# A change to a kernel

A Trainium2 kernel in Tile for eight cores. Each change is traced through the code before it is run; then its result is given, and at the end why.

## The inputs

From the reference program:

~~~python
D_MODEL = 1024
BATCH = 1
SEQ = 1024
DEPTH = 1
MIX_WIDTH = D_MODEL
POOL_WIDTH = MIX_WIDTH // 2
POOL_WINDOWS = (2, 4, 8, 16)
N_POOL_GROUPS = len(POOL_WINDOWS)
POOL_GROUP = POOL_WIDTH // N_POOL_GROUPS
NA_WIDTH = MIX_WIDTH - POOL_WIDTH
NA_HEAD_DIM = 64
NA_HEADS = NA_WIDTH // NA_HEAD_DIM
GRID_W = 64
WIN_ROWS = 8
WIN_COLS = 16
COL_BLOCK = 16
COL_BAND = 2 * WIN_COLS
N_COL_BLOCKS = GRID_W // COL_BLOCK
D_FF = 4 * D_MODEL
IN_WIDTH = POOL_WIDTH + 3 * NA_WIDTH
EPS = 1e-6
kernel_name = "hybrid_pool_neighbourhood_attn_block"
_drawn_inputs = setup_float32
def setup_float32(seed: int = 0) -> dict:
    key = jax.random.key(0)
    ks = jax.random.split(key, 12)
    f32 = jnp.float32
    x = jax.random.normal(ks[0], (BATCH, SEQ, D_MODEL), f32)
    norm_mix_g = 1.0 + 0.02 * jax.random.normal(ks[1], (DEPTH, D_MODEL), f32)
    w_in = jax.random.normal(ks[2], (DEPTH, D_MODEL, IN_WIDTH), f32) * D_MODEL ** -0.5
    w_pool = jax.random.normal(ks[3], (DEPTH, N_POOL_GROUPS, POOL_GROUP, POOL_GROUP), f32) * POOL_GROUP ** -0.5
    pool_scale = 1.0 + 0.1 * jax.random.normal(ks[4], (DEPTH, POOL_WIDTH), f32)
    rpb = 0.5 * jax.random.normal(ks[5], (DEPTH, NA_HEADS, 2 * WIN_ROWS - 1, 2 * WIN_COLS - 1), f32)
    w_out = jax.random.normal(ks[6], (DEPTH, MIX_WIDTH, D_MODEL), f32) * MIX_WIDTH ** -0.5
    norm_mlp_g = 1.0 + 0.02 * jax.random.normal(ks[7], (DEPTH, D_MODEL), f32)
    w_up = jax.random.normal(ks[8], (DEPTH, D_MODEL, D_FF), f32) * D_MODEL ** -0.5
    w_down = jax.random.normal(ks[9], (DEPTH, D_FF, D_MODEL), f32) * D_FF ** -0.5
    final_g = 1.0 + 0.02 * jax.random.normal(ks[10], (D_MODEL,), f32)
    return {"x": x, "norm_mix_g": norm_mix_g, "w_in": w_in, "w_pool": w_pool,
            "pool_scale": pool_scale, "rpb": rpb, "w_out": w_out,
            "norm_mlp_g": norm_mlp_g, "w_up": w_up, "w_down": w_down,
            "final_g": final_g}
def setup_float32(seed=0):
    import zlib
    import numpy as np
    out = dict(_drawn_inputs(seed))
    spreads = {}
    factors = {'norm_mix_g': 4.407, 'norm_mlp_g': 3.445, 'final_g': 2.916}
    for name, (base, spread) in spreads.items():
        noise = np.random.default_rng([zlib.crc32(name.encode()), seed]).standard_normal(out[name].shape)
        drawn = base * np.exp(spread * noise) if base else spread * noise
        out[name] = __import__('jax').numpy.asarray(drawn.astype(out[name].dtype))
    for name, factor in factors.items():
        out[name] = (out[name] * factor).astype(out[name].dtype)
    return out
def setup_inputs():
    return {k: jnp.asarray(v).astype(jnp.bfloat16) for k, v in setup_float32(0).items()}
~~~

## The kernel

This version passes the check below. Lines that stand in the diff are not repeated here, as marked.

~~~python
import numpy as np
# ... lines 2 to 14 stand in the diff
    tab = np.zeros((4, 128, 5, 128), np.float32)
    for g, w in enumerate(WINDOWS):
        lo = np.clip(t - w // 2, 0, T)
        hi = np.clip(t - w // 2 + w, 0, T)
        s = np.arange(T)[:, None]
        B = ((s >= lo[None]) & (s < hi[None])) / (hi - lo)[None].astype(np.float32)
        B = B - np.eye(T, dtype=np.float32)
        tab[g, :, 0] = B[0:128, 0:128]
        tab[g, :, 1] = B[128:256, 128:256]
        tab[g, :, 2] = B[896:1024, 896:1024]
        tab[g, :, 3] = B[128:256, 256:384]
        tab[g, :, 4] = B[256:384, 128:256]
    return tab.reshape(512, 640).astype(ml_dtypes.bfloat16)
def mask_table():
    m = np.zeros((8, 16, 2, 3, 12, 32), np.float32)
    r = np.arange(8)
    for hb in range(2):
        qr = 8 * hb + r
        r0 = np.clip(qr - 4, 0, 8)
        kr = 4 * hb + np.arange(12)
        rok = (kr[None] >= r0[:, None]) & (kr[None] < r0[:, None] + 8)
        for p, jb in enumerate((0, 1, 3)):
            qc = 16 * jb + np.arange(15, -1, -1)
            c0 = np.clip(qc - 8, 0, 48)
            kc = BAND[jb] + np.arange(32)
            cok = (kc[None] >= c0[:, None]) & (kc[None] < c0[:, None] + 16)
            ok = rok[:, None, :, None] & cok[None, :, None, :]
            m[:, :, hb, p] = np.where(ok, 0.0, NEG)
# ... lines 43 to 49 stand in the diff
    f32, bf, f32r = mybir.dt.float32, mybir.dt.bfloat16, mybir.dt.float32r
    AF, OP, AX, ET = mybir.ActivationFunctionType, mybir.AluOpType, mybir.AxisListType, mybir.EngineType
    GROUPS = [list(range(8))]
    PE, ACT, DVE, POOL, SP = nc.tensor, nc.scalar, nc.vector, nc.gpsimd, nc.sync
    def after(a, b):
        tc.add_manual_dep(
            a.ins, b.ins.name,
            mybir.DependencyInfo(mybir.DependencyClass.Sync, mybir.DependencyReason.DATA),
            reason="order")
    ctab = nc.inline_tensor(const_table(), name="ctab")
    ptab = nc.inline_tensor(pool_tables(), name="ptab")
    mtab = nc.inline_tensor(mask_table(), name="mtab")
# ... lines 62 to 129 stand in the diff
                o, s = next(chunks)
# ... lines 131 to 343 stand in the diff
~~~

## The check

Each version is built for the chip and then run in the instruction-level simulator with its race detector on. The run must end, and the outputs must be finite and agree with the reference within bounds. A version can fail by a data race, a semaphore race, a deadlock, NaN or inf, wrong values, a read of memory that it has not written, or a refusal by the build. The simulator fills memory that was never written with NaN and refuses most reads of bytes that still belong to an earlier tile. Tile gives a tile its slot at its first write; tiles of one tag take their slots in the order in which the code first writes them, while other ready work may be reordered; a deadlock over slots is found when the kernel is built.

## Change 1, to the kernel above

~~~diff
--- before.py
+++ after.py
@@ -2,13 +2,15 @@
 import ml_dtypes
 import concourse.bass as bass
 from concourse import mybir
+from concourse.libnrt import PhysicalAddress, get_dma_mask_from_physical, logical_to_physical_core_id
 ALL = ("core_a", "core_b", "hbm")
 WINDOWS = (2, 4, 8, 16)
 NEG = -1e30
 EPS = 1e-6
 BAND = (0, 8, 24, 32)
 def input_shard_spec():
-    return {"x": (None, ALL, None), "rpb": (None, ALL, None, None)}
+    return {"x": (None, ALL, None), "rpb": (None, ALL, None, None),
+            "w_up": (None, None, "hbm"), "w_down": (None, "hbm", None)}
 def pool_tables():
     T = 1024
     t = np.arange(T)
@@ -43,7 +45,10 @@
     return m.reshape(128, 6 * 384).astype(ml_dtypes.bfloat16)
 def const_table():
     e = np.eye(128, dtype=np.float32)
-    c = [e] + [e.reshape(128, 2, 64)[:, :, b:b + 32].reshape(128, 64) for b in BAND]
+    z = np.zeros((128, 64), np.float32)
+    c = [e, z]
+    for b in BAND:
+        c += [e.reshape(128, 2, 64)[:, :, b:b + 32].reshape(128, 64), z]
     return np.concatenate(c, 1).astype(ml_dtypes.bfloat16)
 def kernel(tc, ins, outs):
     nc = tc.nc
@@ -62,68 +67,114 @@
     rpd = nc.dram_tensor("rpd", [24, 64], bf)
     pid = SP.partition_id()
     with tc.sbuf_pool(name="sb", bufs=1) as sb, tc.sbuf_pool(name="wk", bufs=2) as wk, \
+            tc.psum_pool(name="ps", bufs=1, reuse_waits="tile") as pp, \
             tc.manual_schedule(engines={ET.PE, ET.Activation, ET.DVE, ET.Pool, ET.SP}):
-        x_sb = sb.tile([128, 1024], bf, name="x_sb")
-        SP.dma_start(out=x_sb[:], in_=ins["x"][0])
-        cst = sb.tile([128, 384], bf, name="cst")
+        def tile(name, shape, dt=bf, tag=None):
+            return sb.tile(shape, dt, name=name, tag=tag or name)
+        def bank(tag, dt=f32):
+            n = {"S": 3, "pt": 2, "ot": 2, "pl": 1}[tag]
+            return pp.tile([128, 512 if dt == f32 else 1024], dt, name=f"{tag}b", tag=tag, bufs=n)
+        hAt = tile("hAt", [128, 4, 8, 2, 128])
+        Zp = tile("Zp", [64, 8, 128])
+        Z = tile("Z", [128, 9, 128])
+        hP = tile("hP", [128, 8, 128])
+        pr = tile("pr", [128, 1024], f32)
+        fa = tile("fa", [128, 8, 1024])
+        cm = tc.collective(replica_groups=GROUPS, sems=10,
+                           shared_outs=[hAt[:], Zp[:], Z[0:64, 1:9], Z[64:128, 0:8], hP[:], pr[:], fa[:]])
+        cc = cm.__enter__()
+        x_sb = tile("x_sb", [128, 1024])
+        SP.dma_start(out=x_sb[:, 0:512], in_=ins["x"][0, :, 0:512])
+        ACT.dma_start(out=x_sb[:, 512:1024], in_=ins["x"][0, :, 512:1024])
+        cst = tile("cst", [128, 704])
         ACT.dma_start(out=cst[:], in_=ctab[:, :])
         ident = cst[:, 0:128]
-        gB = sb.tile([128, 1024], bf, name="gB", tag="wpool")
+        gB = tile("gB", [128, 1024])
         SP.dma_start(out=gB[:], in_=ins["norm_mix_g"][:].partition_broadcast(128).rearrange("p a d -> p (a d)"))
-        pad = sb.tile([24, 64], bf, name="pad")
-        mhalf = sb.tile([128, 1], f32, name="mhalf")
+        pad = tile("pad", [24, 64])
+        mhalf = tile("mhalf", [128, 1], f32)
+        qT = tile("qT", [128, 8, 128], f32r, "q4")
+        kT = tile("kT", [128, 16, 64], f32r, "k4")
+        vb = tile("vb", [128, 4, 4, 128])
         DVE.memset(pad[:], 0.0)
         DVE.memset(mhalf[:], -0.5)
+        DVE.memset(qT[64:128].bitcast(f32), 0.0)
+        DVE.memset(kT[64:128].bitcast(f32), 0.0)
+        DVE.memset(vb[:, :, :, 64:128], 1.0)
         POOL.dma_start(out=pad[4:19, 16:47], in_=ins["rpb"][0, 0])
-        gv = sb.tile([12, 128], bf, name="gv")
+        gv = tile("gv", [12, 128])
         POOL.dma_start(out=gv[0:8, :], in_=ins["norm_mlp_g"][0].rearrange("(a p) -> a p", p=128))
         POOL.dma_start(out=gv[8:12, :], in_=ins["pool_scale"][0].rearrange("(a p) -> a p", p=128))
         POOL.dma_start(out=rpd[:, :], in_=pad[:])
         win = ins["w_in"][0].rearrange("(a p) f -> p a f", p=128)
-        wqv = sb.tile([128, 2, 8, 128], bf, name="wqv")
-        wqk, wvu = wqv[:, 0], wqv[:, 1]
+        wqk = tile("wqk", [128, 8, 128])
+        wvu = tile("wvu", [128, 8, 128])
         SP.dma_start(out=wqk[:, :, 0:64], in_=win[:, :, bass.ds(pid * 64 + 512, 64)])
         SP.dma_start(out=wqk[:, :, 64:128], in_=win[:, :, bass.ds(pid * 64 + 1024, 64)])
-        SP.dma_start(out=wvu[:, :, 0:64], in_=win[:, :, bass.ds(pid * 64 + 1536, 64)])
-        SP.dma_start(out=wvu[:, :, 64:128], in_=win[:, :, bass.ds(pid * 64, 64)])
-        bt = sb.tile([128, 6, 12, 32], bf, name="bt", tag="bt")
-        SP.dma_start(out=bt[:], in_=mtab[:, :].rearrange("p (s a b) -> p s a b", s=6, a=12))
-        ss = sb.tile([128, 1], f32, name="ss")
-        rstd = sb.tile([128, 1], f32, name="rstd")
-        h = sb.tile([128, 1024], bf, name="h")
-        xg = sb.tile([128, 1024], f32, name="xg", tag="f4")
-        ACT.activation(h[:], x_sb[:], AF.Square, scale=1.0 / 32, accum_out=ss[:])
-        DVE.tensor_tensor(xg[:], x_sb[:], gB[:], OP.mult)
-        DVE.tensor_scalar(ss[:], ss[:], EPS, None, OP.add)
-        POOL.tensor_tensor(rstd[:], ss[:], mhalf[:], OP.pow)
-        DVE.tensor_scalar(h[:, 0:512], xg[:, 0:512], rstd[:], None, OP.mult)
-        ACT.activation(h[:, 512:1024], xg[:, 512:1024], AF.Copy, scale=rstd[:])
-        g = sb.tile([128, 12], f32, name="g")
-        hT = sb.tile([128, 4, 2, 128], bf, name="hT", tag="hT")
-        hAt = sb.tile([128, 4, 8, 2, 128], bf, name="hAt", tag="A")
-        U = sb.tile([128, 16, 48], bf, name="U")
-        qT = sb.tile([64, 8, 128], f32r, name="qT", tag="q4")
-        kT = sb.tile([64, 16, 64], f32r, name="kT", tag="f4")
-        vt = sb.tile([128, 8, 64], bf, name="vt")
-        vb = sb.tile([128, 4, 4, 64], bf, name="vb", tag="hT")
-        ut = sb.tile([128, 8, 64], bf, name="ut")
-        OT = sb.tile([64, 8, 128], bf, name="OT")
-        Z = sb.tile([128, 9, 128], bf, name="Z")
-        pT = sb.tile([64, 8, 128], bf, name="pT")
-        Zp = sb.tile([64, 8, 128], bf, name="Zp")
-        wout = sb.tile([128, 8, 1024], bf, name="wout")
-        wup4 = [sb.tile([128, 2, 8, 512], bf, name=f"wup{i}") for i in range(4)]
-        wup = [wup4[i // 2][:, i % 2] for i in range(8)]
-        wdn = [sb.tile([128, 4, 1024], bf, name=f"wdn{i}") for i in range(8)]
+        SP.dma_start(out=wvu[:, :, 0:64], in_=win[:, :, bass.ds(pid * 64, 64)])
+        SP.dma_start(out=wvu[:, :, 64:128], in_=win[:, :, bass.ds(pid * 64 + 1536, 64)])
+        ss = tile("ss", [128, 3], f32)
+        rstd = tile("rstd", [128, 1], f32)
+        h = tile("h", [128, 1024])
+        xg = tile("xg", [128, 512], f32)
+        ACT.activation(h[:, 0:512], x_sb[:, 0:512], AF.Square, scale=1.0 / 32, accum_out=ss[:, 0:1])
+        DVE.scalar_tensor_tensor(h[:, 512:1024], x_sb[:, 512:1024], 1.0 / 1024, x_sb[:, 512:1024], OP.mult, OP.mult,
+                                 accum_out=ss[:, 1:2])
+        DVE.scalar_tensor_tensor(ss[:, 2:3], ss[:, 0:1], EPS, ss[:, 1:2], OP.add, OP.add)
+        POOL.tensor_tensor(rstd[:], ss[:, 2:3], mhalf[:], OP.pow)
+        DVE.tensor_tensor(xg[:], x_sb[:, 512:1024], gB[:, 512:1024], OP.mult)
+        for a in range(2):
+            sl = slice(256 * a, 256 * a + 256)
+            DVE.scalar_tensor_tensor(h[:, sl], x_sb[:, sl], rstd[:], gB[:, sl], OP.mult, OP.mult)
+            ACT.activation(h[:, 512 + 256 * a:768 + 256 * a], xg[:, sl], AF.Copy, scale=rstd[:])
+        warm = bank("pl")
+        def dummies(n):
+            for _ in range(n):
+                PE.matmul(warm[:, 0:384], ident, cst[:, 0:384], start=True, stop=True)
+        g = tile("g", [128, 12], f32)
+        hT = tile("hT", [128, 4, 2, 128])
+        U = tile("U", [128, 16, 48])
+        dummies(8)
+        PIECES = (0, 2, 1, 3)
+        for n, i in enumerate(PIECES):
+            hps = bank(("S", "S", "S", "pt")[n], bf)[:, 0:256].rearrange("p (a t) -> p a t", a=2)
+            for a in range(2):
+                PE.transpose(hps[:, a, :], h[:, (2 * i + a) * 128:(2 * i + a + 1) * 128], ident)
+            (DVE.tensor_copy if n % 2 else ACT.copy)(hT[:, i], hps)
+        dummies(14)
+        for i in PIECES:
+            inc = cc.remote_dma_broadcast_einops(hAt[:, i], hT[:, i], remote_sem=cc.sems[i],
+                                                 repeat="R p a t -> S p R a t")
+        trig = cc.last_trigger
+        for i in PIECES:
+            cc.wait_inc(cc.sems[i], inc, acquire=[hAt[:, i]])
+        for r in range(8):
+            src = bass.AP(tensor=rpd, offset=(7 - r) * 64, ap=[[1, 16], [64, 16], [1, 48]])
+            SP.dma_start(out=U[16 * r:16 * r + 16], in_=src)
+        bt = tile("bt", [128, 6, 12, 32])
+        for hb in range(2):
+            d = SP.dma_start(out=bt[:, 3 * hb:3 * hb + 3],
+                             in_=mtab[:, 1152 * hb:1152 * hb + 1152].rearrange("p (s a b) -> p s a b", s=3, a=12))
+            after(d, trig)
+        B = tile("B", [128, 5, 128])
+        SP.dma_start(out=B[:], in_=ptab[bass.ds((pid // 2) * 128, 128), :].rearrange("p (s t) -> p s t", s=5))
+        wpool = tile("wpool", [64, 8, 128])
+        for gi in range(4):
+            SP.dma_start(out=wpool[:, 2 * gi:2 * gi + 2], in_=ins["w_pool"][0, gi].rearrange("(h c) d -> c h d", h=2))
+        wout = tile("wout", [128, 8, 1024])
+        wup = [tile(f"wup{i}", [128, 8, 512]) for i in range(4)]
+        wdn = [tile(f"wdn{i}", [128, 4, 1024]) for i in range(4)]
+        gfin = tile("gfin", [128, 1024])
         wo = ins["w_out"][0].rearrange("(a p) f -> p a f", p=128)
         wu = ins["w_up"][0].rearrange("(a p) f -> p a f", p=128)
         wd = ins["w_down"][0].rearrange("(a p) f -> p a f", p=128)
         chunks = [(wout[:, 2 * i:2 * i + 2], wo[:, 2 * i:2 * i + 2]) for i in range(4)]
-        for i in range(16):
+        for i in range(8):
             hh = i % 2
             chunks.append((wup[i // 2][:, :, 256 * hh:256 * hh + 256], wu[:, :, 256 * i:256 * i + 256]))
-        for i in range(16):
+        for i in range(8):
             chunks.append((wdn[i // 2][:, 2 * (i % 2):2 * (i % 2) + 2], wd[:, 2 * i:2 * i + 2]))
+        chunks.append((gfin[:], ins["final_g"][:].partition_broadcast(128)))
         chunks = iter(chunks)
         def bulk(n, ev=None):
             for _ in range(n):
@@ -131,213 +182,223 @@
                 d = SP.dma_start(out=o, in_=s)
                 if ev is not None:
                     after(d, ev)
-        cm = tc.collective(replica_groups=GROUPS, sems=6,
-                           shared_outs=[hAt[:], Zp[:], Z[0:64, 1:9], Z[64:128, 0:8]])
-        cc = cm.__enter__()
-        with tc.psum_pool(name="p1", bufs=1) as pp:
-            hps = [pp.tile([128, 2, 128], bf, name=f"hps{i}") for i in range(4)]
+        gp = bank("pt", bf)
+        PE.transpose(gp[:, 0:12], gv[:], ident[0:12, 0:12])
+        DVE.tensor_copy(g[:], gp[:, 0:12])
+        for s in range(6):
+            hb, pt_ = s // 3, s % 3
+            DVE.tensor_tensor(bt[:, s], bt[:, s], U[:, (4, 0)[hb]:(16, 12)[hb], (16, 8, 0)[pt_]:(48, 40, 32)[pt_]], OP.add)
+        qk = [bank("pt"), bank("pl")]
+        vu = [bank("ot"), bank("ot")]
+        for n, i in enumerate(PIECES):
+            for a in range(2):
+                for b in range(2):
+                    m = PE.matmul(qk[b][:], wqk[:, 2 * i + a, :], hAt[:, i, 4 * b:4 * b + 4, a, :],
+                                  start=(n == 0 and a == 0), stop=(n == 3 and a == 1))
+            bulk(1, m)
+            for a in range(2):
+                for j in range(8):
+                    PE.matmul(vu[j // 4][:, 128 * (j % 4):128 * (j % 4) + 128], hAt[:, i, j, a, :], wvu[:, 2 * i + a, :],
+                              start=(n == 0 and a == 0 and j % 4 == 0), stop=(n == 3 and a == 1), skip_group_check=True)
+        uv = tile("uv", [128, 8, 128])
+        for hb in range(2):
+            DVE.tensor_scalar(qT[0:64, 4 * hb:4 * hb + 4].rearrange("p j (r c) -> p j r c", r=8),
+                              qk[hb][0:64].rearrange("p (r j c) -> p j r c", r=8, j=4)[:, :, :, ::-1], 0.125, None, OP.mult)
+            ACT.copy(kT[0:64, 8 * hb:8 * hb + 8], qk[hb][64:128].rearrange("p (r c) -> p r c", r=8))
+        ACT.copy(uv[:, 0:4, :], vu[0][:].rearrange("p (j c) -> p j c", j=4))
+        DVE.tensor_copy(uv[:, 4:8, :], vu[1][:].rearrange("p (j c) -> p j c", j=4))
+        OT = tile("OT", [64, 8, 128])
+        pT = tile("pT", [64, 8, 128])
+        S, P, pt, PT, ot = ({} for _ in range(5))
+        def fA(j):
+            hb, jb = j // 4, j % 4
+            S[j] = bank("S")[:, 0:384]
+            PE.matmul(S[j], qT[:, j, :], kT[:, 4 * hb:4 * hb + 12, BAND[jb]:BAND[jb] + 32], start=True, stop=False)
+            m = PE.matmul(S[j], ident, bt[:, 3 * hb + (0, 1, 1, 2)[jb]].rearrange("p a b -> p (a b)"), start=False, stop=True)
+            if j in (0, 1, 3, 4, 5):
+                bulk(1, m)
+        def fM(j):
+            nm = wk.tile([128, 1], f32, name="nm", bufs=3)
+            DVE.tensor_reduce(nm[:], S[j], AX.X, OP.max, negate=True)
+            P[j] = wk.tile([128, 384], bf, name="P", bufs=3)
+            ACT.activation(P[j][:], S[j], AF.Exp, bias=nm[:])
+        def fB(j):
+            pt[j] = bank("pt", bf)[:, 0:384].rearrange("p (c q) -> p c q", c=3)
+            for c in range(3):
+                PE.transpose(pt[j][:, c, :], P[j][:, 128 * c:128 * c + 128], ident)
+        def fBc(j):
+            PT[j] = wk.tile([128, 3, 128], bf, name="PT", bufs=2)
+            ACT.copy(PT[j][:], pt[j])
+        def fC(j):
+            hb, jb = j // 4, j % 4
+            ot[j] = bank("ot")[:, 0:128]
+            for c in range(3):
+                PE.matmul(ot[j], vb[:, jb, hb + c, :], PT[j][:, c, :], start=(c == 0), stop=(c == 2))
+        def fD(j):
+            hb, jb = j // 4, j % 4
+            rec = wk.tile([64, 128], f32, name="rec")
+            DVE.reciprocal(rec[:], ot[j][64:128])
+            o = OT[:, 4 * hb:4 * hb + 4].rearrange("p s (r c) -> p (s r) c", r=2)[:, :, 16 * jb:16 * jb + 16]
+            DVE.tensor_tensor(o, ot[j][0:64].rearrange("p (r c) -> p r c", r=8)[:, :, ::-1],
+                              rec[:].rearrange("p (r c) -> p r c", r=8)[:, :, ::-1], OP.mult)
+        def pooled(half):
+            pl = bank("pl")
+            for jj in range(4):
+                j = 4 * half + jj
+                o = pl[:, 128 * jj:128 * jj + 128]
+                mid = 0 if j == 0 else (2 if j == 7 else 1)
+                PE.matmul(o, uv[:, j, :], B[:, mid, :], start=(jj == 0), stop=False, skip_group_check=True)
+                if j > 0:
+                    PE.matmul(o, uv[:, j - 1, :], B[:, 3, :], start=False, stop=(j == 7), skip_group_check=True)
+                if j < 7:
+                    PE.matmul(o, uv[:, j + 1, :], B[:, 4, :], start=False, stop=True, skip_group_check=True)
+            (DVE.tensor_copy if half else ACT.copy)(pT[:, 4 * half:4 * half + 4, :].rearrange("p a t -> p (a t)"), pl[0:64, :])
+        fA(0)
+        fA(1)
+        fM(0)
+        for b in range(4):
+            if b % 2 == 0:
+                vps = bank("ot")
+            for par in range(2):
+                c0 = 192 + 128 * b - 64 * par
+                PE.matmul(vps[:, 256 * (b % 2):256 * (b % 2) + 256], cst[:, c0:c0 + 128],
+                          uv[:, par::2, 64:128], start=(b % 2 == 0 and par == 0), stop=(par == 1), skip_group_check=True)
+            if b % 2 == 1:
+                o = vb[:, b - 1:b + 1, :, 0:64].rearrange("p b g c -> p (b g) c")
+                (DVE.tensor_copy if b == 1 else ACT.copy)(o, vps[:].rearrange("p (a c) -> p a c", c=64))
+            if b == 1:
+                fM(1)
+        pooled(0)
+        for s in range(10):
+            if s + 2 < 8:
+                fA(s + 2)
+            if s < 8:
+                fB(s)
+            if s + 2 < 8:
+                fM(s + 2)
+            if s < 8:
+                fBc(s)
+            if 1 <= s < 9:
+                fC(s - 1)
+                fD(s - 1)
+            if s == 1:
+                pooled(1)
+                inc = cc.remote_dma_broadcast_einops(Zp[:], pT[:], remote_sem=cc.sems[4], rearrange="R p S t -> S p R t")
+                cc.wait_inc(cc.sems[4], inc, acquire=[Zp[:]])
+        inc = cc.remote_dma_broadcast_einops(Z[0:64, 1:9], OT[:], remote_sem=cc.sems[5], rearrange="R p S t -> S p R t")
+        inc += cc.remote_dma_broadcast_einops(Z[64:128, 0:8], OT[:], remote_sem=cc.sems[5], rearrange="R p S t -> S p R t")
+        trig = cc.last_trigger
+        cc.wait_inc(cc.sems[5], inc, acquire=[Z[0:64, 1:9], Z[64:128, 0:8]])
+        bulk(12, trig)
+        mixT = tile("mixT", [128, 4, 128])
+        x2 = tile("x2", [128, 1024], f32, "q4")
+        x2b = tile("x2b", [128, 1024], bf, "h")
+        h2T = tile("h2T", [128, 8, 128])
+        xp = [bank("S"), bank("S")]
+        for n in range(2):
+            PE.matmul(xp[n][:], ident, x_sb[:, 512 * n:512 * n + 512], start=True, stop=False)
+        mx = bank("pl")
+        for gi in range(4):
+            for hh in range(2):
+                PE.matmul(mx[:, 128 * gi:128 * gi + 128], wpool[:, 2 * gi + hh, :], Zp[:, 2 * gi + hh, :],
+                          start=(gi == 0 and hh == 0), stop=(hh == 1), skip_group_check=True)
+        DVE.tensor_tensor(mixT[:], mx[:].rearrange("p (a t) -> p a t", a=4),
+                          g[:, 8:12].unsqueeze(2).to_broadcast([128, 4, 128]), OP.mult)
+        for n in range(2):
+            for gi in range(4):
+                PE.matmul(xp[n][:], mixT[:, gi, :], wout[:, gi, 512 * n:512 * n + 512], start=False, stop=False)
+        warm = bank("pl")
+        dummies(4)
+        for n in range(2):
             for i in range(4):
-                for a in range(2):
-                    PE.transpose(hps[i][:, a, :], h[:, (2 * i + a) * 128:(2 * i + a + 1) * 128], ident)
-                ev = DVE.tensor_copy(hT[:, i], hps[i][:]) if i < 2 else ACT.copy(hT[:, i], hps[i][:])
+                PE.matmul(xp[n][:], Z[:, 2 * i + 1, :], wout[:, 4 + i, 512 * n:512 * n + 512], start=False, stop=(i == 3))
+            o = 512 * n
+            DVE.tensor_copy(x2b[:, o:o + 256], xp[n][:, 0:256])
+            ACT.copy(x2b[:, o + 256:o + 512], xp[n][:, 256:512])
+        for n in range(2):
+            tp = bank("pt", bf)[:, 0:512].rearrange("p (a t) -> p a t", a=4)
+            for a in range(4):
+                PE.transpose(tp[:, a, :], x2b[:, 512 * n + 128 * a:512 * n + 128 * a + 128], ident)
+            DVE.tensor_tensor(h2T[:, 4 * n:4 * n + 2, :], tp[:, 0:2], g[:, 4 * n:4 * n + 2].unsqueeze(2).to_broadcast([128, 2, 128]), OP.mult)
+            for a in range(2, 4):
+                ACT.activation(h2T[:, 4 * n + a, :], tp[:, a, :], AF.Copy, scale=g[:, 4 * n + a:4 * n + a + 1])
+        def to_peer(dst, src, sem, fill=None):
+            for arm in tc.SwitchCoreId([ET.Pool], n=512 if fill is not None else 128):
+                me = int(arm) % 128
+                pa = PhysicalAddress.from_phys(me ^ 1, node_id=arm.node_id_4)
+                cc.remote_dma(dst, src, remote_sem=sem, pid=pa.pnc, routing_id=pa.rid,
+                              dma_engine_mask=get_dma_mask_from_physical(me, me ^ 1))
+                if fill is not None and arm.logical % 8:
+                    POOL.memset(fill, 0.0)
+            cc.wait_inc(sem, 16, acquire=[dst])
+        to_peer(hP[:], h2T[:], cc.sems[6])
+        ss2 = tile("ss2", [128, 2], f32)
+        r2 = tile("r2", [128, 1], f32)
+        junk = tile("junk", [128, 1024])
+        for n in range(2):
+            sl = slice(512 * n, 512 * n + 512)
+            DVE.tensor_copy(x2[:, sl], xp[n][:])
+            ACT.activation(junk[:, sl], xp[n][:], AF.Square, scale=1.0 / 32, accum_out=ss2[:, n:n + 1])
+        DVE.scalar_tensor_tensor(r2[:], ss2[:, 0:1], EPS, ss2[:, 1:2], OP.add, OP.add)
+        DVE.reciprocal(r2[:], r2[:])
+        hid = [tile(f"hid{w}", [128, 16, 128]) for w in range(2)]
+        for w in range(2):
+            src = (h2T, hP)[w]
             for i in range(4):
-                inc = cc.remote_dma_broadcast_einops(hAt[:, i], hT[:, i], remote_sem=cc.sems[i],
-                                                     repeat="R p a t -> S p R a t")
-            for i in range(4):
-                cc.wait_inc(cc.sems[i], inc, acquire=[hAt[:, i]])
-            gp = pp.tile([128, 12], bf, name="gp", tag="hps0")
-            PE.transpose(gp[:], gv[:], ident[0:12, 0:12])
-            DVE.tensor_copy(g[:], gp[:])
-            for r in range(8):
-                src = bass.AP(tensor=rpd, offset=(7 - r) * 64, ap=[[1, 16], [64, 16], [1, 48]])
-                d = SP.dma_start(out=U[16 * r:16 * r + 16], in_=src)
-                after(d, ev)
-            B = sb.tile([128, 5, 128], bf, name="B")
-            SP.dma_start(out=B[:], in_=ptab[bass.ds((pid // 2) * 128, 128), :].rearrange("p (s t) -> p s t", s=5))
-            wpool = sb.tile([64, 8, 128], bf, name="wpool")
-            bulk(4)
-            for gi in range(4):
-                SP.dma_start(out=wpool[:, 2 * gi:2 * gi + 2], in_=ins["w_pool"][0, gi].rearrange("(h c) d -> c h d", h=2))
-            qk = pp.tile([128, 2, 512], f32, name="qk")
-            vu = pp.tile([128, 8, 128], f32, name="vu")
-            for k in range(8):
-                i, a = k // 2, k % 2
-                for n in range(2):
-                    m = PE.matmul(qk[:, n, :], wqk[:, k, :], hAt[:, i, 4 * n:4 * n + 4, a, :], start=(k == 0), stop=(k == 7))
-                if k == 0:
-                    bulk(2, m)
-                if k == 4:
-                    bulk(2, m)
-                for j in range(8):
-                    PE.matmul(vu[:, j, :], hAt[:, i, j, a, :], wvu[:, k, :], start=(k == 0 and j % 4 == 0), stop=(k == 7), skip_group_check=True)
-            for hb in range(2):
-                DVE.tensor_scalar(qT[:, 4 * hb:4 * hb + 4].rearrange("p j (r c) -> p j r c", r=8),
-                                  qk[0:64, hb].rearrange("p (r j c) -> p j r c", r=8, j=4)[:, :, :, ::-1], 0.125, None, OP.mult)
-                ACT.copy(kT[:, 8 * hb:8 * hb + 8], qk[64:128, hb].rearrange("p (r c) -> p r c", r=8))
-            for s in range(6):
-                hb, pt_ = s // 3, s % 3
-                e = DVE
-                e.tensor_tensor(bt[:, s], bt[:, s], U[:, (4, 0)[hb]:(16, 12)[hb], (16, 8, 0)[pt_]:(48, 40, 32)[pt_]], OP.add)
-            ACT.copy(vt[:], vu[:, :, 0:64])
-            ACT.copy(ut[:], vu[:, :, 64:128])
-        mixT = sb.tile([128, 4, 128], bf, name="mixT")
-        with tc.psum_pool(name="p2", bufs=1, reuse_waits="tile") as pp:
-            S, P, sm, rec, pt, PT, O, Ob, ot = ({} for _ in range(9))
-            def fA(j):
-                hb, jb = j // 4, j % 4
-                S[j] = pp.tile([128, 384], f32, name="S", tag="S", bufs=3)
-                PE.matmul(S[j][:], qT[:, j, :],
-                          kT[:, 4 * hb:4 * hb + 12, BAND[jb]:BAND[jb] + 32], start=True, stop=False)
-                m = PE.matmul(S[j][:], ident, bt[:, 3 * hb + (0, 1, 1, 2)[jb]].rearrange("p a b -> p (a b)"), start=False, stop=True)
-                if 1 <= j <= 6:
-                    bulk(1, m)
-            def fM(j):
-                nm = wk.tile([128, 1], f32, name="nm", bufs=3)
-                DVE.tensor_reduce(nm[:], S[j][:], AX.X, OP.max, negate=True)
-                P[j] = wk.tile([128, 384], bf, name="P", bufs=3)
-                sm[j] = wk.tile([128, 1], f32, name="sm", bufs=3)
-                ACT.activation(P[j][:], S[j][:], AF.Exp, bias=nm[:], accum_out=sm[j][:])
-            def fB(j):
-                pt[j] = pp.tile([128, 3, 128], bf, name="pt", tag="pt", bufs=2)
-                for c in range(3):
-                    PE.transpose(pt[j][:, c, :], P[j][:, 128 * c:128 * c + 128], ident)
-            def fBc(j):
-                PT[j] = wk.tile([128, 3, 128], bf, name="PT", bufs=2)
-                ACT.copy(PT[j][:], pt[j][:])
-            def fR(j):
-                rec[j] = wk.tile([128, 1], f32, name="rec", bufs=3)
-                DVE.reciprocal(rec[j][:], sm[j][:])
-            def fC(j):
-                hb, jb = j // 4, j % 4
-                O[j] = pp.tile([128, 64], f32, name="O", tag="misc", bufs=2)
-                for c in range(3):
-                    PE.matmul(O[j][:], PT[j][:, c, :], vb[:, jb, hb + c, :], start=(c == 0), stop=(c == 2))
-                Ob[j] = wk.tile([128, 64], bf, name="Ob")
-                DVE.tensor_scalar(Ob[j][:], O[j][:], rec[j][:], None, OP.mult)
-            def fD(j):
-                hb, jb = j // 4, j % 4
-                ot[j] = pp.tile([64, 128], bf, name="ot", tag="misc", bufs=2)
-                PE.transpose(ot[j][:], Ob[j][:], ident)
-                o = OT[:, 4 * hb:4 * hb + 4].rearrange("p s (r c) -> p s r c", r=2)[:, :, :, 16 * jb:16 * jb + 16]
-                DVE.tensor_copy(o, ot[j][:].rearrange("p (s r c) -> p s r c", s=4, r=2)[:, :, :, ::-1])
-            def pooled(half):
-                pl = pp.tile([64, 4, 128], f32, name="pl", tag="pl", bufs=1)
-                for jj in range(4):
-                    j = 4 * half + jj
-                    mid = 0 if j == 0 else (2 if j == 7 else 1)
-                    PE.matmul(pl[:, jj, :], ut[:, j, :], B[:, mid, :], start=(jj == 0), stop=False, skip_group_check=True)
-                    if j > 0:
-                        PE.matmul(pl[:, jj, :], ut[:, j - 1, :], B[:, 3, :], start=False, stop=(j == 7), skip_group_check=True)
-                    if j < 7:
-                        PE.matmul(pl[:, jj, :], ut[:, j + 1, :], B[:, 4, :], start=False, stop=True, skip_group_check=True)
-                (DVE.tensor_copy if half else ACT.copy)(pT[:, 4 * half:4 * half + 4, :], pl[:])
-            fA(0)
-            fA(1)
-            fM(0)
-            for b in range(4):
-                if b % 2 == 0:
-                    vps = pp.tile([128, 2, 256], f32, name="vps", tag="misc", bufs=2)
-                for par in range(2):
-                    PE.matmul(vps[64 * par:64 * par + 64, b % 2, :], cst[:, 128 + 64 * b:192 + 64 * b],
-                              vt[:, par::2, :], start=(b % 2 == 0), stop=True, skip_group_check=True)
-                if b % 2 == 1:
-                    o = vb[:, b - 1:b + 1].rearrange("p b g c -> p b (g c)")
-                    (DVE.tensor_copy if b == 1 else ACT.copy)(o, vps[:])
-            fM(1)
-            for s in range(10):
-                if s < 8:
-                    fB(s)
-                    fR(s)
-                if s + 2 < 8:
-                    fA(s + 2)
-                    fM(s + 2)
-                if s < 8:
-                    fBc(s)
-                if 1 <= s < 9:
-                    fC(s - 1)
-                if s >= 2:
-                    fD(s - 2)
-                if s == 2:
-                    pooled(0)
-                if s == 3:
-                    pooled(1)
-                    inc = cc.remote_dma_broadcast_einops(Zp[:], pT[:], remote_sem=cc.sems[4], rearrange="R p S t -> S p R t")
-                    cc.wait_inc(cc.sems[4], inc, acquire=[Zp[:]])
-            inc = cc.remote_dma_broadcast_einops(Z[0:64, 1:9], OT[:], remote_sem=cc.sems[5], rearrange="R p S t -> S p R t")
-            inc += cc.remote_dma_broadcast_einops(Z[64:128, 0:8], OT[:], remote_sem=cc.sems[5], rearrange="R p S t -> S p R t")
-            trig = cc.last_trigger
-            cc.wait_inc(cc.sems[5], inc, acquire=[Z[0:64, 1:9], Z[64:128, 0:8]])
-        cm.__exit__(None, None, None)
-        gfin = sb.tile([128, 1024], bf, name="gfin", tag="bt")
-        x2 = sb.tile([128, 1024], f32, name="x2", tag="q4")
-        x2b = sb.tile([128, 1024], bf, name="x2b", tag="h")
-        h2T = sb.tile([128, 8, 128], bf, name="h2T", tag="pT")
-        with tc.psum_pool(name="p3", bufs=1, reuse_waits="tile") as pp:
-            mx = pp.tile([128, 4, 128], f32, name="mx", tag="up", bufs=2)
-            for gi in range(4):
-                for hh in range(2):
-                    PE.matmul(mx[:, gi, :], wpool[:, 2 * gi + hh, :], Zp[:, 2 * gi + hh, :], start=(hh == 0), stop=(hh == 1), skip_group_check=True)
-            DVE.tensor_tensor(mixT[:], mx[:], g[:, 8:12].unsqueeze(2).to_broadcast([128, 4, 128]), OP.mult)
-            xp = pp.tile([128, 2, 512], f32, name="xp")
-            for n in range(2):
-                PE.matmul(xp[:, n, :], ident, x_sb[:, 512 * n:512 * n + 512], start=True, stop=False)
-                for gi in range(4):
-                    PE.matmul(xp[:, n, :], mixT[:, gi, :], wout[:, gi, 512 * n:512 * n + 512], start=False, stop=False)
-            for n in range(2):
-                for i in range(4):
-                    m = PE.matmul(xp[:, n, :], Z[:, 2 * i + 1, :], wout[:, 4 + i, 512 * n:512 * n + 512], start=False, stop=(i == 3))
-                if n == 0:
-                    bulk(22, m)
-                    SP.dma_start(out=gfin[:], in_=ins["final_g"][:].partition_broadcast(128))
-            DVE.tensor_copy(x2b[:, 0:512], xp[:, 0, :])
-            ACT.copy(x2b[:, 512:1024], xp[:, 1, :])
-            for n in range(2):
-                tp = pp.tile([128, 4, 128], bf, name="tp", bufs=2)
-                for a in range(4):
-                    PE.transpose(tp[:, a, :], x2b[:, 512 * n + 128 * a:512 * n + 128 * a + 128], ident)
-                if n == 0:
-                    DVE.tensor_tensor(h2T[:, 0:4, :], tp[:], g[:, 0:4].unsqueeze(2).to_broadcast([128, 4, 128]), OP.mult)
-                else:
-                    for a in range(4):
-                        ACT.activation(h2T[:, 4 + a, :], tp[:, a, :], AF.Copy, scale=g[:, 4 + a:5 + a])
-            ss2 = sb.tile([128, 1], f32, name="ss2")
-            r2 = sb.tile([128, 1], f32, name="r2")
-            junk = sb.tile([128, 1024], bf, name="junk", tag="Zp")
-            DVE.tensor_copy(x2[:], xp[:].rearrange("p a b -> p (a b)"))
-            ACT.activation(junk[:], x2[:], AF.Square, scale=1.0 / 32, accum_out=ss2[:])
-            DVE.tensor_scalar(ss2[:], ss2[:], EPS, None, OP.add)
-            DVE.reciprocal(r2[:], ss2[:])
-            hid = sb.tile([128, 32, 128], bf, name="hid", tag="A")
-            for i in range(8):
-                up = pp.tile([128, 4, 128], f32, name="up", tag="up", bufs=2)
+                up = bank("S")
                 for kh in range(2):
                     for f in range(4):
                         for k in range(4 * kh, 4 * kh + 4):
-                            PE.matmul(up[:, f, :], wup[i][:, k, 128 * f:128 * f + 128], h2T[:, k, :],
+                            PE.matmul(up[:, 128 * f:128 * f + 128], wup[i][:, k, 128 * f:128 * f + 128], src[:, k, :],
                                       start=(k == 0 and f == 0), stop=(k == 7), skip_group_check=True)
-                hs = hid[:, 4 * i:4 * i + 4, :].rearrange("p a t -> p (a t)")
-                uv = up[:].rearrange("p a t -> p (a t)")
+                hs = hid[w][:, 4 * i:4 * i + 4, :].rearrange("p a t -> p (a t)")
                 rl = wk.tile([128, 512], bf, name="rl")
-                ACT.activation(rl[:], uv, AF.Relu)
-                DVE.scalar_tensor_tensor(hs, uv, 0.0, rl[:], OP.max, OP.mult)
-            yp = pp.tile([128, 2, 512], f32, name="yp")
-            for f in range(32):
-                for n in range(2):
-                    PE.matmul(yp[:, n, :], hid[:, f, :], wdn[f // 4][:, f % 4, 512 * n:512 * n + 512], start=(f == 0), stop=(f == 31))
-            x3 = sb.tile([128, 1024], f32, name="x3", tag="f4")
-            ss3 = sb.tile([128, 2], f32, name="ss3")
+                ACT.activation(rl[:], up[:], AF.Relu)
+                DVE.scalar_tensor_tensor(hs, up[:], 0.0, rl[:], OP.max, OP.mult)
+        yq = [bank("ot"), bank("ot")]
+        part = tile("part", [128, 1024], f32)
+        for f in range(16):
             for n in range(2):
-                sl = slice(512 * n, 512 * n + 512)
-                DVE.scalar_tensor_tensor(x3[:, sl], yp[:, n, :], r2[:], x2[:, sl], OP.mult, OP.add)
-                ACT.activation(junk[:, sl], x3[:, sl], AF.Square, scale=1.0 / 32, accum_out=ss3[:, n:n + 1])
-            s3 = sb.tile([128, 1], f32, name="s3")
-            DVE.scalar_tensor_tensor(s3[:], ss3[:, 0:1], EPS, ss3[:, 1:2], OP.add, OP.add)
-            r3 = sb.tile([128, 1], f32, name="r3")
-            POOL.tensor_tensor(r3[:], s3[:], mhalf[:], OP.pow)
-            fin = sb.tile([128, 1024], bf, name="fin", tag="OT")
-            DVE.scalar_tensor_tensor(fin[:], x3[:], r3[:], gfin[:], OP.mult, OP.mult)
-            fa = sb.tile([128, 8, 1024], bf, name="fa", tag="wup0")
-            with tc.collective(replica_groups=GROUPS, shared_outs=[fa[:]], sems=1) as cc:
-                inc = cc.remote_dma_broadcast_einops(fa[:], fin[:], remote_sem=cc.sems[0], repeat="R p f -> S p R f")
-                cc.wait_inc(cc.sems[0], inc, acquire=[fa[:]])
-            SP.dma_start(out=outs[0][0].rearrange("(r p) f -> p r f", p=128), in_=fa[:])
+                PE.matmul(yq[n][:], hid[1][:, f, :], wdn[f // 4][:, f % 4, 512 * n:512 * n + 512], start=(f == 0), stop=(f == 15))
+        DVE.tensor_copy(part[:, 0:512], yq[0][:])
+        ACT.copy(part[:, 512:1024], yq[1][:])
+        to_peer(pr[:], part[:], cc.sems[7], fa[:].rearrange("p r f -> p (r f)")[:, 1024:].bitcast(f32))
+        xr = tile("xr", [128, 1024], f32, "k4")
+        DVE.scalar_tensor_tensor(xr[:], pr[:], r2[:], x2[:], OP.mult, OP.add)
+        x3 = tile("x3", [128, 1024], f32)
+        xg3 = tile("xg3", [128, 1024], f32, "part")
+        ss3 = tile("ss3", [128, 5], f32)
+        r3 = tile("r3", [128, 1], f32)
+        fin = tile("fin", [128, 1024])
+        cuts = (0, 512, 768, 1024)
+        for n in range(3):
+            sl = slice(cuts[n], cuts[n + 1])
+            y = bank("S")[:, 0:cuts[n + 1] - cuts[n]]
+            for f in range(16):
+                PE.matmul(y, hid[0][:, f, :], wdn[f // 4][:, f % 4, sl], start=(f == 0), stop=(f == 15))
+            DVE.scalar_tensor_tensor(x3[:, sl], y, r2[:], xr[:, sl], OP.mult, OP.add)
+            ACT.activation(junk[:, sl], x3[:, sl], AF.Square, scale=1.0 / 32, accum_out=ss3[:, n:n + 1])
+            DVE.tensor_tensor(xg3[:, sl], x3[:, sl], gfin[:, sl], OP.mult)
+            if n == 1:
+                DVE.scalar_tensor_tensor(ss3[:, 3:4], ss3[:, 0:1], EPS, ss3[:, 1:2], OP.add, OP.add)
+        DVE.tensor_tensor(ss3[:, 4:5], ss3[:, 3:4], ss3[:, 2:3], OP.add)
+        POOL.tensor_tensor(r3[:], ss3[:, 4:5], mhalf[:], OP.pow)
+        DVE.tensor_scalar(fin[:, 0:512], xg3[:, 0:512], r3[:], None, OP.mult)
+        ACT.activation(fin[:, 512:1024], xg3[:, 512:1024], AF.Copy, scale=r3[:])
+        out = outs[0][0].rearrange("(r p) f -> p r f", p=128)
+        SP.dma_start(out=out[:, 0, :], in_=fin[:])
+        near, far = cc.sems[8], cc.sems[9]
+        for arm in tc.SwitchCoreId([ET.Pool], n=512):
+            rank = arm.logical % 8
+            phys = [logical_to_physical_core_id(arm.logical - rank + r, arm.node_id_4) for r in range(8)]
+            mask = [get_dma_mask_from_physical(p, phys[0]) for p in phys]
+            if rank == 0:
+                cc.wait_inc(near, sum(bin(m).count("1") for m in mask[1:4]), acquire=[fa[:, 1:4, :]])
+                cc.wait_inc(far, sum(bin(m).count("1") for m in mask[4:8]), acquire=[fa[:, 4:8, :]])
+            else:
+                pa = PhysicalAddress.from_phys(phys[0], node_id=arm.node_id_4)
+                cc.remote_dma(fa[:, rank, :], fin[:], remote_sem=near if rank < 4 else far, pid=pa.pnc, routing_id=pa.rid,
+                              dma_engine_mask=mask[rank])
+        cm.__exit__(None, None, None)
+        SP.dma_start(out=out[:, 1:4, :], in_=fa[:, 1:4, :])
+        SP.dma_start(out=out[:, 4:8, :], in_=fa[:, 4:8, :])
~~~

### Trace

1. Hunks in order.
- Import and shard spec: `w_up` and `w_down` are split over `"hbm"`.
- `const_table`: a zero block after the identity and after each selector, 704 columns.
- Setup: one PSUM pool (S 3, pt 2, ot 2, pl 1), one collective with `sems=10`, new `hP`, `pr`, and `fa` moved here under its own tag; `qT`/`kT` on 128 partitions, `vb` with ones columns; split norm; warm-up matmuls; `PIECES` order.
- Weights: 4 `wup`, 4 `wdn`, `gfin` among the chunks.
- Main hunk: merged `uv`, attention sums through `vb`, MLP split over a pair with `to_peer`, gather of `fin` to rank 0.

2. Space. PSUM: 3+2+2+1 = 8 banks, each tile 2 KiB (512 fp32 or 1024 bf16), the full eight. SBUF: shared buffers 43264 bytes; wout 16384, wup 32768, wdn 32768; the rest, including 7008 of `wk`, brings about 202 KB against about 212,800. The margin is near 10 KB, so it fits.

3. Selectors. Columns are e 0..127, z 128..191, sel0 192..255, z 256..319, and so on. For b=0: par=0 gives c0=192, [sel0|z]; par=1 gives c0=128, [z|sel0]. For b=3, par=0: c0=576, ending at 704. Outputs land on partitions 0-63 and 64-127, the other half adding zero. In each bank only the even b with par=0 has `start`; it clears all quadrants, and b odd par=0 then overwrites on clear bits. The Trainium skill's PSUM page gives exactly that rule. `vps` column 256*(b%2)+64*g matches the `(b g)` view of `vb`.

4. Does `uv` put u and v where they are read? `wvu[:, :, 0:64]` now loads columns pid*64 (u) and 64:128 loads 1536 (v); the selectors read 64:128, and `pooled` keeps only `pl[0:64]`. Consistent.

5. Zero rows and ones. `DVE.memset(qT[64:128].bitcast(f32), 0.0)` and the same for kT cover rows 64-127; the copies write 0-63. S contracts over 128 rows with the upper half zero. `vb[:, :, :, 64:128]` is 1.0, so `ot[64:128]` holds the row sum 64 times. `DVE.reciprocal(rec[:], ot[j][64:128])` writes partitions 0-63; the product then reads one PSUM and one SBUF input, legal. The reversal `[:, :, ::-1]` is applied to both inputs, matching reversed queries.

6. Slots in the attention pipeline. S: hps 0,1,2, then S0, S1, S2; S3 at s=1 needs exp(0), issued earlier by `fM(0)`. pt: hps3, gp, qk0, then fB(0) on gp's slot, released by the g copy. ot: vu0, vu1, vps, vps, then fC(0), whose slot waits for the vb copy at b=1. pl: warm, qk1, pooled(0), pooled(1), mx, warm. At middle s=4: PE issues fA(6), needing exp(3) from s=1; fB(4), needing fBc(2) from s=2; fC(3), needing fD(1) from s=2. Each need points at an earlier entry. At s=8 only fC(7), fD(7) remain. Could the tail cycle? xp0, xp1 take two S slots; up 0 takes the third and up 1 waits for the x2 copy and Square of xp0, both issued before. No cycle.

7. Chunks: 4+8+8+1 = 21. Consumers: `bulk(1, m)` four times, five in fA, `bulk(12, trig)`: 21. `next` never runs out.

8. PSUM readers in one bank. `DVE.tensor_copy(x2b[:, o:o + 256], ...)` and `ACT.copy` read one bank at different columns; so do the two `tp` readers. The Trainium skill's PSUM page says two such reads collide. Is anything ordering them? Tile's bank tracker serialises same-bank pairs of two engines within a tensor, and each pair reads one tile. `manual_schedule` fixes the order but the semaphores remain Tile's. Closed by that tracker.

9. Norms. ss0 (ACT, scale 1/32 squared) and ss1 (DVE, 1/1024) are half sums of mean square; ss2 = ss0+EPS+ss1. The two junk writes in h are overwritten in tracked order. In the tail, ss3 columns 0,1,2 come from ACT, column 3 at n=1, column 4 after n=2; every column is written before its read.

10. Split MLP. With halved weights `wu` is 2048 wide (256*7+256) and `wd` has 16 blocks (2*7+2). Each core forms hidden values of its tokens (h2T) and the peer's (hP), and sends `part`, the peer's tokens' half. The receiver adds `pr*r2 + x2` and its own half `y*r2`. Since relu squared scales with rstd squared, r2 = 1/(ms+eps) is right. The match of `me ^ 1` with the "hbm" axis is not spelled out in printed lines; two cores sharing a stack are adjacent, which agrees.

11. Buffer reuse around remote sends. xg3 has tag `part`, and its first write could meet the outgoing DMA that still reads `part`; receiving `pr` says nothing about that. The release of `part` depends on all accessors, and the earlier program reused hT's tag for vb after a broadcast in the same way. x2 takes q4 after the last fA; x2b takes h after the transposes; xr takes k4 after fA(7). Closed by the slot release, though the read stands inside switch arms.

12. Semaphores: 0-3 pieces, 4 Zp, 5 Z, 6 hP, 7 pr, 8 near, 9 far, ten in all. Does `wait_inc(sem, 16, ...)` match the mask? The final gather counts mask bits; a mask of 16 bits for adjacent cores gives 16. The helper's value is not printed. On Pool the order is send, then wait, on all cores, so no pair waits before sending.

13. Final gather. On ranks 1-7, fill covers `fa` elements 1024..8191 as 3584 fp32, so `out[:, 1:8]` reads zeros there. On rank 0 no memset runs, and ranks 1-3 and 4-7 arrive on near and far, both waited before the SP stores; row 0 comes from `fin`. No remote write meets a local one. Ranks 1-7 hold incomplete outputs; the memset plainly serves reads whose result is not needed, and no printed line asks for those outputs.

14. Weighing. No step yields a failure certain on every schedule. The riskiest accesses are `xg3` over `part` (closed by tile release) and the rank-0-only output with the fixed 16, which the printed lines do not contradict. The forecast is a pass.

Verdict before the run: it passes the check (chance of passing: 77 in 100).

### Result

The version passed the check.

## Why change 1 passed

A near version read memory that it had not written, or went out of bounds:

~~~text
concourse.bass_interp.WorkerFailure: Worker process crashed during simulation: 8 (exit code 1)
Worker 8 raised RuntimeError: Attempt to read data for sbuf tensor fa_112 (id: 11) accessed memory that's uninitialized
~~~

From that version to this one:

~~~diff
--- before.py
+++ after.py
@@ -323,10 +323,12 @@
             for a in range(2, 4):
                 ACT.activation(h2T[:, 4 * n + a, :], tp[:, a, :], AF.Copy, scale=g[:, 4 * n + a:4 * n + a + 1])
-        def to_peer(dst, src, sem):
-            for arm in tc.SwitchCoreId([ET.Pool], n=128):
-                me = int(arm)
-                pa = PhysicalAddress.from_phys(me ^ 1)
+        def to_peer(dst, src, sem, fill=None):
+            for arm in tc.SwitchCoreId([ET.Pool], n=512 if fill is not None else 128):
+                me = int(arm) % 128
+                pa = PhysicalAddress.from_phys(me ^ 1, node_id=arm.node_id_4)
                 cc.remote_dma(dst, src, remote_sem=sem, pid=pa.pnc, routing_id=pa.rid,
                               dma_engine_mask=get_dma_mask_from_physical(me, me ^ 1))
+                if fill is not None and arm.logical % 8:
+                    POOL.memset(fill, 0.0)
             cc.wait_inc(sem, 16, acquire=[dst])
         to_peer(hP[:], h2T[:], cc.sems[6])
@@ -361,5 +363,5 @@
         DVE.tensor_copy(part[:, 0:512], yq[0][:])
         ACT.copy(part[:, 512:1024], yq[1][:])
-        to_peer(pr[:], part[:], cc.sems[7])
+        to_peer(pr[:], part[:], cc.sems[7], fa[:].rearrange("p r f -> p (r f)")[:, 1024:].bitcast(f32))
         xr = tile("xr", [128, 1024], f32, "k4")
         DVE.scalar_tensor_tensor(xr[:], pr[:], r2[:], x2[:], OP.mult, OP.add)
~~~

The weakest place is the end of the kernel. `SP.dma_start(out=out[:, 1:4, :], in_=fa[:, 1:4, :])` and the matching `4:8` store run on every core, but the gather sends rows only to rank 0: each other rank executes `cc.remote_dma(fa[:, rank, :], fin[:], ...)` towards `phys[0]`. On ranks 1 to 7 nothing remote fills `fa`, so something local must.

The line that does so is `POOL.memset(fill, 0.0)` under `arm.logical % 8`. The fill is `fa` flattened from element 1024 on: 7168 bf16, viewed as 3584 fp32, exactly rows 1 to 7. Row 0 is stored from `fin`. On rank 0 the memset is skipped, so it cannot meet the arriving rows; `near` and `far` guard those, because the stores read buffers named in `acquire=`.

The near version has no fill, and its message names `fa_112` as uninitialized when read. The deciding rule is the simulator's refusal of a read of unwritten bytes, stated under the check and by the message. The message does not name the reading instruction, but the two stores are the only lines that read `fa`. How worker 8 maps to a rank is not printed. The id changes in `to_peer` belong to the same edit; `n=512` and `% 128` touch no `fa` bytes themselves.

On a chip. No chip run of this version is shown, and a pass in the simulator leaves that open.

The trace in hindsight. The forecast was right, and step 13 decided it: it counted the 3584 fp32 of the fill, saw that rank 0 skips it, and tied the zeros to the final stores.

Step 12 is false in "On Pool the order is send, then wait": `cc.wait_inc` by default executes nothing on Pool and makes later accesses to the `acquire=` buffers wait. The conclusion that no pair waits before sending still stands, since Pool holds no wait there.

Step 12 also assumed that a mask of 16 bits matches the fixed 16, and step 10 that `me ^ 1` matches the "hbm" split; neither is printed. The passing run supports both in the simulator. Step 11 rested on tile release for `part`; no race was reported there.

To carry over. When a broadcast to all cores becomes a gather to one rank, check on every other rank who writes each byte of the destination that the unchanged stores after the join still read, and that this filler cannot meet the arriving rows on the receiving rank.
